# A change to a kernel

A Trainium2 kernel in raw Bass. Each change is traced through the code before it is run; then its result is given, and at the end why.

## The inputs

From the reference program:

~~~python
D_MODEL = 1024
BATCH = 1
SEQ = 256
DEPTH = 1
ATTN_HEADS = 8
ATTN_KV_HEADS = 2
ATTN_GROUP = ATTN_HEADS // ATTN_KV_HEADS
ATTN_HEAD_DIM = 64
ATTN_WIDTH = ATTN_HEADS * ATTN_HEAD_DIM
KV_WIDTH = ATTN_KV_HEADS * ATTN_HEAD_DIM
WINDOW = 128
ATTN_BLOCK = 128
HGRN_HEADS = 4
HGRN_DK = 128
HGRN_DV = 128
HGRN_WIDTH = HGRN_HEADS * HGRN_DK
HGRN_V_WIDTH = HGRN_HEADS * HGRN_DV
HGRN_CHUNK = 32
N_BRANCHES = 2
IN_WIDTH = ATTN_WIDTH + 2 * KV_WIDTH + 2 * HGRN_WIDTH + 2 * HGRN_V_WIDTH + N_BRANCHES * D_MODEL
PEER_HEADS = 8
PEER_N_KEYS = 128
PEER_N_EXPERTS = PEER_N_KEYS * PEER_N_KEYS
PEER_KEY_DIM = 128
PEER_TOPK = 16
PEER_TOKEN_BLOCK = 128
EPS = 1e-6
MASK_VALUE = -1e30
N_MEM = 256
D_MIX = D_MODEL
D_A = D_MIX // 4
D_B = D_MIX // 4
D_C = D_MIX // 2
H_A = 4
H_B = 4
H_C = 4
DH_A = D_A // H_A
DH_B = D_B // H_B
DH_C = D_C // H_C
CHUNK = 128
CONV_B = 31
CONV_C = 4
CONV_F = 3
N_XHEADS = 4
DH_X = D_MODEL // N_XHEADS
D_FF = ((8 * D_MODEL // 3 + 255) // 256) * 256
def setup_inputs(seed=0):
    out = dict(first_inputs(seed))
    for name, value in second_inputs(seed + 1).items():
        if name != "x":
            out[name + "_2"] = value
    return out
def setup_inputs(seed=0):
    import zlib
    import numpy as np
    out = dict(_drawn_inputs(seed))
    spreads = {}
    factors = {'hgrn_lb_logits': 3.351,
     'norm_mix_g_2': 2.989,
     'b_igate_2': 64.0,
     'ln_a_g_2': 8.0,
     'ln_a_b_2': 8.0,
     'conv_b_b_2': 4.061,
     'gn_b_g_2': 8.0,
     'gn_b_b_2': 8.0,
     'conv_c_b_2': 3.574,
     'hn_c_g_2': 7.824,
     'skip_c_2': 8.0,
     'norm_x_g_2': 8.0,
     'norm_mem_g_2': 8.0,
     'norm_ffn_g_2': 11.962,
     'conv_f_b_2': 17.227,
     'final_g_2': 7.844}
    for name, (base, spread) in spreads.items():
        noise = np.random.default_rng([zlib.crc32(name.encode()), seed]).standard_normal(out[name].shape)
        drawn = base * np.exp(spread * noise) if base else spread * noise
        out[name] = __import__('jax').numpy.asarray(drawn.astype(out[name].dtype))
    for name, factor in factors.items():
        out[name] = (out[name] * factor).astype(out[name].dtype)
    return out
~~~

## The kernel

This version passes the check below. Parts that the changes do not touch are left out, as marked.

~~~python
from contextlib import ExitStack
import numpy as np
import concourse.bass as bass
from concourse import mybir
ALU = mybir.AluOpType
ACT = mybir.ActivationFunctionType
F32 = mybir.dt.float32
F32R = mybir.dt.float32r
BF16 = mybir.dt.bfloat16
F16 = mybir.dt.float16
U32 = mybir.dt.uint32
I32 = mybir.dt.int32
AX = mybir.AxisListType.X
P = 128
D = 1024
T = 256
TB = 2
KD = D // P
# ... lines 19 to 23 left out
NRAW = 4
NSPL = 3
# ... lines 26 to 31 stand in the diff
    ("w_in_g", 16),
    ("w_ap", 4),
# ... lines 34 to 49 left out
    ("w_down", 22),
]
# ... lines 52 to 58 stand in the diff
CON2 = [
    ("mean64", 128), ("mean128", 128), ("ones", 128), ("causal", 128), ("sel", 512), ("lng", 256), ("lnb", 256),
# ... lines 61 to 63 left out
def offsets(table):
# ... lines 65 to 69 left out
KOFF, NKEEP = offsets(KEEP)
# ... lines 71 to 74 left out
BASE, NU = {}, 0
for _name, _k in STREAMS:
    BASE[_name] = NU
    NU += _k
def pair_table():
# ... lines 80 to 86 left out
    last, freed, first, n = [], [], {}, {"ev_act": 0, "ev_dve": 0}
    for name, a, b, size, by in stages:
        first[name] = len(last)
# ... lines 90 to 93 left out
    return last, freed, first
# ... lines 95 to 101 stand in the diff
    return BASE["w2_t"] + 6 <= slot < BASE["w2_t"] + 14
# ... lines 103 to 118 left out
U1_STEPS = (1,) * 13 + (2,)
SEMS = """
hi lo_dve lo_pool w acc0 acc1 acc2 ev_act ev_dve
n_sq n_sum n_rstd n_scaled n_scaled0 n_tr n_hi n_lo r_add r_part final half
sig lb_dve lb_act at_bias at_pe at_act at_dve hi_ev hg_pe hg_act hg_dve mg_sum mg_hi mg_lo
sc_pe sc_act rt_pe rt_act rt_dve g_og g_pe g_mul ca_hi ca_lo
wsT wg_hi wg_lo gr_pe gr_act gr_dve ma_pe ma_act ma_dve ma_pool mb_pe mb_act mb_dve mc_pe mc_act mc_dve
# ... lines 126 to 131 stand in the diff
        self.sem, self.n = sem, 0
    def __call__(self, ins):
        self.n += 1
        return ins.then_inc(self.sem, 1)
class Side:
# ... lines 137 to 150 left out
            self.step()
# ... lines 152 to 158 stand in the diff
            return c.enter_context(nc.sbuf_tensor(name, [P, n], dt))
        def sem(name):
            return ctx.enter_context(nc.semaphore(name))
        banks = [ctx.enter_context(nc.psum_tensor(f"bank{i}", [P, 512], F32)) for i in range(8)]
# ... lines 163 to 166 left out
        xres = sb("xres", 2048)
        hTh = sb("hTh", 2048, F32R)
        hTl = sb("hTl", 2048, F32R)
        small = sb("small", 256)
# ... lines 171 to 182 left out
        first_cut = (sb("first_h", 2 * T, F32R), sb("first_l", 2 * T, F32R))
# ... lines 184 to 186 left out
        with ExitStack() as c:
            A2 = sb("A2", 32768, c=c)
        with ExitStack() as c:
            R3 = (sb("R3h", 4096, F32R, c), sb("R3l", 4096, F32R, c))
            A3 = sb("A3", 24576, c=c)
        A4 = sb("A4", 8192)
# ... lines 193 to 198 stand in the diff
        def pick(tile, at, table):
            def f(name, a=0, b=None):
                o, n = table[name]
                return tile[:, at + o + a:at + o + (n if b is None else b)]
            return f
        def t3(ap, a):
            return ap.rearrange("p (a b) -> p a b", a=a)
# ... lines 206 to 213 left out
        def a2(at, n):
            return A2[:, at:at + n]
        at0 = NCON2 + D + 1536
# ... lines 217 to 219 left out
        K_ = pick(keep, 0, KOFF)
        ident = K_("ident")
        hTv = (t3(hTh[:, :], KD), t3(hTl[:, :], KD))
# ... lines 223 to 276 left out
        keys = a2(26112, 2048)
        val = a2(30208, 256)
        idx = a2(30464, 256)
        idxf = a2(30720, 256)
        best = a2(30976, 128)
        posu = a2(31104, 384)
# ... lines 283 to 289 stand in the diff
            return t3((hTh, hTl)[part][:, :], 8)[:, n % 8, :]
        memx = a3(0, 2048)
# ... lines 292 to 298 stand in the diff
        kT2 = t3(memx, 8)
# ... lines 300 to 350 left out
        def pe_program(e):
# ... lines 352 to 358 left out
            def mm(o, l, r, st=True, sp_=True):
                return e.matmul(o, l, r, start=st, stop=sp_, skip_group_check=True)
            def three(o, a, b, start, stop):
                mm(o, a[0], b[0], start, False)
                mm(o, a[0], b[1], False, False)
                return mm(o, a[1], b[0], False, stop)
# ... lines 365 to 443 left out
            def norm_head(j, src, u0, spins):
# ... lines 445 to 451 left out
                bk = 4 + pair[0] % 3
                use(bk)
                spin(spins[2], 7)
                for i in range(2):
                    wv = two(unit(u0 + i), KD)
                    for k in range(KD):
# ... lines 458 to 461 left out
                        ins = three(banks[bk][:, 256 * i:256 * i + 256], [z[:, k, :] for z in wv],
                                    [z[:, k, :] for z in hTv], k == 0, k == KD - 1)
# ... lines 464 to 467 left out
                free[bk] = (s[by], n_ev)
# ... lines 469 to 475 stand in the diff
                    wv = [z.rearrange("p (n k c) -> p n k c", n=per, k=K) for z in unit(i)]
                    for j in range(per):
                        n = u * per + j
                        q = pair[0]
                        bk = 4 + q % 3
                        if n % 2 == 0:
                            use(bk)
# ... lines 483 to 490 stand in the diff
                            by, n_ev = PAIR_FREED[q]
                            free[bk] = (s[by], n_ev)
                            pair[0] += 1
                    ins.then_inc(s["w"], 1)
                    if after:
                        after(u)
                    side.step(steps[(i + 1) % len(steps)])
            def lin_A(u0, src, K, N, bks, ready, pair=True, split=None):
# ... lines 499 to 508 left out
                units = K // per
                for u in range(units - 2 if pair else units):
                    ready(u * per)
                    wv = [t3(z, per) for z in unit(u0 + u)]
                    block(u, 0, wv)
                    mid.step()
                    block(u, 1, wv).then_inc(s["w"], 1)
# ... lines 516 to 523 left out
                block(units - 1, 0, wb).then_inc(s["acc0"], 1)
                if nh == 2:
                    block(units - 2, 1, wa, 0)
                    block(units - 1, 1, wb, 0).then_inc(s["acc1"], 1)
                    if split is not None:
                        for c in range(2):
                            if c:
                                e.wait_ge(s["r_add"], 4 * split + 1)
# ... lines 532 to 543 left out
                    else:
                        block(units - 2, 1, wa, 1).then_inc(s["w"], 1)
                        block(units - 1, 1, wb, 1).then_inc(s["w"], 1)
                else:
                    block(units - 2, 1, wa).then_inc(s["w"], 1)
                    block(units - 1, 1, wb).then_inc(s["w"], 1)
                side.step()
            def attention(blk):
# ... lines 552 to 554 left out
                for h2 in range(4):
                    use(h2)
                    pb = t3(banks[h2][:, :], 2)
# ... lines 558 to 597 left out
            def hgrn_inner(z):
                e.wait_ge(s["hg_dve"], 12)
                bk = (7, 3)[z]
# ... lines 601 to 634 left out
            def hgrn():
# ... lines 636 to 660 left out
                for z in range(2):
                    e.wait_ge(s["hg_act"], 8 + z)
                    use(1 + z)
                    mm(banks[1 + z][:, :], C1("mean128"), h_sq[:, z * 512:(z + 1) * 512]).then_inc(s["hg_pe"], 1)
                    free[1 + z] = (s["hg_dve"], 22 + z)
                yield
            def routing(b):
                for _ in range(29):
                    yield
                e.wait_ge(s["rt_dve"], 4 * b + 2)
                use(b)
                for q, z in enumerate([sel_i[0], sel_i[1], bex]):
                    ins = tr(banks[b][:, q * P:(q + 1) * P], z)
                ins.then_inc(s["rt_pe"], 1)
                free[b] = (s["rt_dve"], 4 * b + 3)
                yield
# ... lines 677 to 684 stand in the diff
                    use(bk)
                    for q in range(OB):
                        for j in range(2):
                            ins = mm(banks[bk][:, q * 64:(q + 1) * 64], o1[:, q // 2, :, q % 2], o2[:, q // 2, j, :, q % 2],
# ... lines 689 to 842 left out
            def cross_scores(h2, b):
                e.wait_ge(s["ev_act"], PAIR_FREED[PAIR["w_xq"] + 2 * h2 + 1][1])
                use(b)
                pb = t3(banks[b][:, :], 2)
# ... lines 847 to 892 left out
            wv = [t3(z, KD) for z in unit(i)]
# ... lines 894 to 896 left out
            wv = [t3(z, KD) for z in unit(i + 1)]
# ... lines 898 to 916 left out
            lin_A(BASE["w_out"], mrg, KD, D, (0, 1, 2, 3), lambda k: e.wait_ge(s["mg_lo"], k // 2 + 1),
# ... lines 918 to 921 left out
            for b in range(TB):
                for g in range(4):
                    e.wait_ge(s["ev_act"], PAIR_FREED[PAIR["w_pq"] + 2 * g + 1][1])
                    use(g)
                    for q in range(4):
                        ins = mm(banks[g][:, q * P:(q + 1) * P], qT[:, 4 * g + q, b * P:(b + 1) * P],
                                 keys[:, (4 * g + q) * P:(4 * g + q + 1) * P])
# ... lines 929 to 938 stand in the diff
                if n == 62:
# ... lines 940 to 942 left out
                both = [n] if n < 126 else [126, 127]
# ... lines 944 to 949 stand in the diff
                                 [z[:, h * 512:(h + 1) * 512] for z in w], m == 0, m == 127)
# ... lines 951 to 957 left out
                else:
                    ins.then_inc(s["acc0"], 1)
                    down(1, 126, 0)
                    down(1, 127, 0).then_inc(s["acc1"], 1)
# ... lines 962 to 968 stand in the diff
            side.lists[0].append(bridge())
# ... lines 970 to 981 left out
            for i in range(2):
                wv = [t3(z, 4) for z in unit(BASE["w2_v"] + i)]
# ... lines 984 to 1024 left out
            lin_A(BASE["w_down"], aF, 22, D, (0, 1, 2, 3), lambda k: e.wait_ge(s["ff_lo"], k + 1), split=4)
        def act_program(e):
# ... lines 1027 to 1029 left out
            def act(o, i, func, **kw):
                return e.activation(o, i, func, **kw)
# ... lines 1032 to 1038 left out
            def squares(src, scratch, b, h):
                o = b * D + h * 512
                act(scratch[:, o:o + 512], src[:, o:o + 512], ACT.Square, scale=float(D ** -0.5),
                    accum_out=small[:, 4 * b + h:4 * b + h + 1]).then_inc(s["n_sq"], 1)
# ... lines 1043 to 1047 left out
            def part_squares(r, scratch):
                for b, h, n in ((0, 0, 512), (0, 1, 512), (1, 0, 512), (1, 1, 256)):
# ... lines 1050 to 1054 left out
                    act(scratch[:, o:o + n], xres[:, o:o + n], ACT.Square, scale=float(D ** -0.5),
                        accum_out=small[:, 4 * b + h:4 * b + h + 1]).then_inc(s["n_sq"], 1)
# ... lines 1057 to 1073 left out
            def lin_T(u0, units, evict, after=None, per=1, steps=(1,)):
                for u in range(units):
                    i = u0 + u
                    hi(i + 2)
                    if (u + 1) * per % 2 == 0:
                        q = pair[0]
                        e.wait_ge(s["w"], i + 1)
                        evict((u + 1) * per - 2, t3(banks[4 + q % 3][:, :], 2))
                        pair[0] += 1
                    if after:
                        after(u)
                    side.step(steps[(i + 1) % len(steps)])
# ... lines 1086 to 1124 left out
            def hgrn():
# ... lines 1126 to 1141 left out
                for b in range(TB):
                    e.wait_ge(s["hg_pe"], b + 3)
                    act(kdT[:, b], t3(banks[b][:, :], 4), ACT.Copy).then_inc(s["hg_act"], 1)
# ... lines 1145 to 1156 left out
                e.wait_ge(own.sem, own.n)
# ... lines 1158 to 1161 left out
                act(yhT[0].rearrange("p a b -> p (a b)"), yo, ACT.Copy).then_inc(s["hg_act"], 1)
                yield
            def late_gates():
# ... lines 1165 to 1170 left out
                for n in range(8):
# ... lines 1172 to 1175 left out
                    e.wait_ge(s["ev_act"], PAIR_FREED[PAIR["w_in_g"] + n][1])
                    act(z, z, ACT.Sigmoid).then_inc(s["sig"], 1)
                    yield
            def routing(b):
                for _ in range(21):
                    yield
                e.wait_ge(s["rt_dve"], 4 * b + 1)
                act(bex, bex, ACT.Exp).then_inc(s["rt_act"], 1)
                yield
                for _ in range(8):
                    yield
# ... lines 1187 to 1199 stand in the diff
                        yield
# ... lines 1201 to 1218 left out
            def gate_rows():
# ... lines 1220 to 1223 left out
                e.wait_ge(own.sem, own.n)
# ... lines 1225 to 1233 left out
            def mixer_a():
# ... lines 1235 to 1237 left out
                act(yT[0][:, 0:2, :], t3(vg, 2), ACT.Copy).then_inc(s["ma_act"], 1)
                side.marks.add("y_a")
                yield
            def mixer_b():
# ... lines 1242 to 1252 left out
                e.wait_ge(own.sem, own.n)
# ... lines 1254 to 1349 left out
            def copy_to(dst, n0=0):
                return lambda n, pb: act(dst[:, n0 + n:n0 + n + 2, :], pb, ACT.Copy).then_inc(s["ev_act"], 1)
# ... lines 1352 to 1356 left out
            act(W(0)[0][:, 0:512], raw[0][:, 0:512], ACT.Copy).then_inc(s["hi_half"], 1)
            e.wait_ge(s_raw[0], 16)
            act(W(0)[0][:, 512:UNIT], raw[0][:, 512:UNIT], ACT.Copy).then_inc(s["hi"], 1)
# ... lines 1360 to 1362 left out
            act(W(1)[0][:, 0:512], raw[1][:, 0:512], ACT.Copy).then_inc(s["hi_half"], 1)
            norm_hi_tiles(0, "g_mix", range(3, 6))
            act(W(1)[0][:, 512:UNIT], raw[1][:, 512:UNIT], ACT.Copy).then_inc(s["hi"], 1)
# ... lines 1366 to 1373 left out
            act(av, banks[6][:, 256:512], ACT.Copy).then_inc(s["ev_act"], 1)
            pair[0] += 1
            def take_in(n, pb):
                dst, func = [(q_s, ACT.Silu), (f_s, ACT.Sigmoid), (hg_s, ACT.Copy)][n // 4]
                act(t3(dst, 4)[:, n % 4:n % 4 + 2, :], pb, func).then_inc(s["ev_act"], 1)
# ... lines 1379 to 1383 left out
            for b in range(TB):
                e.wait_ge(s["w"], BASE["w_in_hi"] + 4)
                act(hi_s[:, b * 512:(b + 1) * 512], banks[5 + b][:, :], ACT.Copy).then_inc(s["hi_ev"], 1)
            def take_gate(n, pb):
                act(ga[:, n:n + 2, :] if n < 8 else gh[:, n - 8:n - 6, :], pb, ACT.Copy).then_inc(s["ev_act"], 1)
# ... lines 1389 to 1393 left out
            def merge_hi(n, pb=None):
                if n:
                    e.wait_ge(s["mg_sum"], n // 2)
                    act(mrg[0][:, n - 2:n, :], ga[:, n - 2:n, :], ACT.Copy).then_inc(s["mg_hi"], 1)
# ... lines 1398 to 1407 left out
            for b in range(TB):
                for g in range(4):
                    e.wait_ge(s["sc_pe"], 4 * b + g + 1)
# ... lines 1411 to 1419 stand in the diff
            side.drain()
            def first_cuts(u):
                if u == 64:
# ... lines 1423 to 1428 stand in the diff
                    side.drain()
                cut_acts(n + 2)
# ... lines 1431 to 1437 stand in the diff
            side.step()
# ... lines 1439 to 1447 left out
            act(wgp[0][:, :], C2("wgate"), ACT.Copy).then_inc(s["wg_hi"], 1)
            def take2(n0):
                def f(n, pb):
# ... lines 1451 to 1454 left out
                    act(dst, pb, func).then_inc(s["ev_act"], 1)
# ... lines 1456 to 1466 left out
            act(vg, banks[4 + pair[0] % 3][:, :], ACT.Gelu).then_inc(s["ev_act"], 1)
# ... lines 1468 to 1530 left out
        def dve_program(e):
# ... lines 1532 to 1534 left out
            def again():
                e.wait_ge(own.sem, own.n)
            def ts(o, i, s1, s2, op0, op1=ALU.bypass):
                if s2 is None:
                    return e.tensor_scalar(o, i, s1, None, op0)
                return e.tensor_scalar(o, i, s1, s2, op0, op1)
            def tt(o, a, b, op):
                return e.tensor_tensor(o, a, b, op)
            def stt(o, a, z, b, op0, op1, **kw):
                return e.scalar_tensor_tensor(o, a, z, b, op0, op1, **kw)
# ... lines 1545 to 1625 left out
            def lin_T(u0, units, evict=None, before=None, per=1, steps=(1,)):
                for u in range(units):
                    i = u0 + u
                    lo(i + 2)
                    if before:
                        before(u)
                    if (u + 1) * per % 2 == 0:
                        q = pair[0]
                        if evict:
                            e.wait_ge(s["w"], i + 1)
                            evict((u + 1) * per - 2, t3(banks[4 + q % 3][:, :], 2))
                        pair[0] += 1
                    side.step(steps[(i + 1) % len(steps)])
# ... lines 1639 to 1691 left out
            def hgrn():
# ... lines 1693 to 1737 left out
                for n in range(7):
                    pb = banks[n % 3]
# ... lines 1740 to 1804 left out
            def routing(b):
# ... lines 1806 to 1829 left out
                tt(t3(bex, 8), bv, bv[:, :, 0:1].to_broadcast([P, 8, 16]), ALU.subtract).then_inc(s["rt_dve"], 1)
# ... lines 1831 to 1851 left out
                tt(t3(bex, 8), t3(bex, 8), scw[:, 392:400].unsqueeze(2).to_broadcast([P, 8, 16]), ALU.mult
                   ).then_inc(s["rt_dve"], 1)
# ... lines 1854 to 1856 left out
                e.tensor_copy(t3(iT[:, :], 3)[:, :, b * P:(b + 1) * P], t3(banks[b][:, 0:384], 3)
                              ).then_inc(s["rt_dve"], 1)
                gt = t3(iT[:, 2 * T + b * P:2 * T + (b + 1) * P], 64)
                e.wait_ge(s["rt_dve"], 4 * b + 3)
# ... lines 1861 to 1863 left out
                own(ts(gt, gt, GATE_UP, None, ALU.mult))
                again()
# ... lines 1866 to 1872 stand in the diff
                o1, o2 = t4(oh1[:, :], OP, P), og[:, :].rearrange("p (m j i r) -> p m j i r", m=OP, j=2, r=2)
# ... lines 1874 to 1880 stand in the diff
                    shape = [P, OP, P, 2]
                    tt(o1, io.unsqueeze(1).to_broadcast(shape), rows.unsqueeze(2).to_broadcast(shape), ALU.is_equal)
                    shape = [P, OP, 64, 2]
                    if G:
                        e.wait_ge(s["g_og"], G)
                    own(tt(eq, io[:, lo64:lo64 + 64, :].unsqueeze(1).to_broadcast(shape),
                           cols_.unsqueeze(2).to_broadcast(shape), ALU.is_equal))
                    shape = [P, OP, 2, 64, 2]
                    again()
# ... lines 1890 to 1913 stand in the diff
                e.wait_ge(s_mem, 32)
# ... lines 1915 to 1940 left out
            def gate_rows():
# ... lines 1942 to 1944 left out
                ts(t0, banks[0][32:36, 0:256], C2("bf")[0:4, :], None, ALU.add).then_inc(s["gr_dve"], 1)
# ... lines 1946 to 1949 left out
                tt(t1, lf, t1, ALU.subtract).then_inc(s["gr_dve"], 1)
# ... lines 1951 to 1973 left out
                ts(t0[:, P:T], pm[:, P:T], -1.0, mm_[:, P - 1:P], ALU.mult, ALU.add).then_inc(s["gr_dve"], 1)
# ... lines 1975 to 2061 left out
            def mixer_c():
# ... lines 2063 to 2094 left out
                for h in range(4):
                    e.wait_ge(s["hd_act"], 11 + h)
                    pb = banks[h]
# ... lines 2098 to 2174 left out
            for b, landed in enumerate([s_in, s_in2]):
                e.wait_ge(landed, 16)
                o = b * D + 512
                stt(scr[:, o:o + 512], xres[:, o:o + 512], 1.0 / D, xres[:, o:o + 512], ALU.mult, ALU.mult,
                    accum_out=small[:, 4 * b + 1:4 * b + 2]).then_inc(s["x_sq"], 1)
# ... lines 2180 to 2185 left out
            tt(l[:, 0:512], raw[0][:, 0:512], h[:, 0:512].bitcast(F32), ALU.subtract).then_inc(s["lo_dve"], 1)
# ... lines 2187 to 2190 left out
            tt(l[:, 512:UNIT], raw[1][:, 512:UNIT], h[:, 512:UNIT].bitcast(F32), ALU.subtract).then_inc(s["lo_dve"], 1)
# ... lines 2192 to 2196 left out
            tt(lbs[:, 8:12], l1, lbs[:, 0:4], ALU.subtract).then_inc(s["lb_dve"], 1)
# ... lines 2198 to 2216 left out
            def merge_a(n, pb):
                e.wait_ge(s["sig"], 3 + n // 2)
                tt(ga[:, n:n + 2, :], ga[:, n:n + 2, :], pb, ALU.mult).then_inc(s["ev_dve"], 1)
            def merge_h(n, pb):
                e.wait_ge(s["sig"], 7 + n // 2)
                tt(gh[:, n:n + 2, :], gh[:, n:n + 2, :], pb, ALU.mult).then_inc(s["ev_dve"], 1)
# ... lines 2223 to 2239 left out
            e.wait_ge(s_rest, 16)
# ... lines 2241 to 2261 stand in the diff
            lin_T(BASE["w_xk"], 6)
# ... lines 2263 to 2265 left out
            tt(wgp[1][:, :], C2("wgate"), wgp[0][:, :].bitcast(F32), ALU.subtract).then_inc(s["wg_lo"], 1)
# ... lines 2267 to 2327 left out
            e.wait_ge(s["n_rstd"], 16)
            z = xres[:, D + 512:2 * D]
            stt(z, z, small[:, 6:7], gfin2[:, 512:D], ALU.mult, ALU.mult).then_inc(s["final"], 1)
        def pool_program(e):
            side = Side()
            own = Own(s["own_pool"])
            def lo(i):
                if i < NU and LOW[i][0] == "lo_pool":
                    e.wait_ge(s["hi"], i + 1)
                    h, l = W(i)
                    e.tensor_tensor(l, raw[i % NRAW][:, :], h.bitcast(F32), ALU.subtract).then_inc(s["lo_pool"], 1)
            def rstd(r, blocks=range(TB)):
                for b in blocks:
# ... lines 2341 to 2349 stand in the diff
                e.tensor_tensor(hq, hq, mhalf.to_broadcast([P, 8]), ALU.pow).then_inc(s["hd_pool"], 1)
# ... lines 2351 to 2357 left out
            def mem_norm():
                for _ in range(4):
                    yield
                rstd(2)
# ... lines 2362 to 2367 stand in the diff
            h, l = W(0)
            e.tensor_tensor(l[:, 512:UNIT], raw[0][:, 512:UNIT], h[:, 512:UNIT].bitcast(F32), ALU.subtract
# ... lines 2370 to 2386 left out
            units(BASE["u"], 128)
            for n in range(128):
# ... lines 2389 to 2396 stand in the diff
            rstd(4)
# ... lines 2398 to 2415 left out
            e.wait_ge(s["r_add"], 19)
            e.tensor_tensor(xg[:, D:D + 512], xres[:, D:D + 512], gfin2[:, 0:512], ALU.mult).then_inc(s["f_xd"], 1)
            rstd(7, (1,))
        def sp_program(e):
            def fetch(i):
# ... lines 2421 to 2428 left out
                e.dma_start(raw[i % NRAW][:, :], wdram[name][k]).then_inc(s_raw[i % NRAW], 16)
            def fetch_to(i):
                while at[0] < min(i, NU):
                    fetch(at[0])
                    at[0] += 1
            at = [0]
            e.dma_start(xres[:, 0:D], x[0:P, :]).then_inc(s_in, 16)
            e.dma_start(xres[:, D:2 * D], x[P:2 * P, :]).then_inc(s_in2, 16)
            e.dma_start(keep[:, 0:NFIRST], keep_d[:, 0:NFIRST]).then_inc(s_keep, 16)
            name, k = UNITS[0]
            e.dma_start(raw[0][:, 0:512], wdram[name][k][:, 0:512]).then_inc(s_w0, 16)
            e.dma_start(raw[0][:, 512:UNIT], wdram[name][k][:, 512:UNIT]).then_inc(s_raw[0], 16)
            at[0] = 1
            fetch_to(2)
            e.dma_start(keep[:, NFIRST:NKEEP], keep_d[:, NFIRST:NKEEP]).then_inc(s_rest, 16)
            e.dma_start(A1[:, c0_at:c0_at + NCON0], con0_d).then_inc(s_con0, 16)
            e.dma_start(A1[:, c1_at:c1_at + NCON1], con1_d).then_inc(s_con1, 16)
# ... lines 2446 to 2461 stand in the diff
            e.dma_start(gfin2, gf2_d.partition_broadcast(P)).then_inc(s_gf2, 16)
            fetch_to(NU)
# ... lines 2464 to 2467 left out
            e.dma_start(out[P:2 * P, 512:D], xres[:, D + 512:2 * D]).then_inc(s_out, 16)
# ... lines 2469 to 2491 left out
def shape_constants():
# ... lines 2493 to 2498 left out
    return {
        "ident": np.eye(P), "mean128": np.full((P, P), 1.0 / 128),
        "mean64": (i[:, None] // 64 == i[None, :] // 64) / 64.0, "ones": np.ones((P, P)), "dist": dist,
        "wmask": np.where((dist >= 0) & (dist < P), 0.0, NEG),
# ... lines 2503 to 2508 stand in the diff
    per = UNIT // (K * P)
    a = w.reshape(K, P, N, P).transpose(2, 1, 0, 3)
    return np.ascontiguousarray(a.reshape(N // per, per, P, K * P).transpose(0, 2, 1, 3).reshape(N // per, P, -1))
def tiles_A(w):
    K, N = w.shape[0] // P, w.shape[1]
# ... lines 2514 to 2524 left out
def layout(a):
# ... lines 2526 to 2570 left out
    for name, table, off, n in (("keep", KEEP, KOFF, NKEEP), ("con0", CON0, OFF0, NCON0), ("con1", CON1, OFF1, NCON1),
                                ("con2", CON2, OFF2, NCON2)):
        o[name] = fill(off, n, {k: v[k] for k, _ in table})
    o["keys"] = np.ascontiguousarray(a["peer_keys"][0].transpose(3, 1, 0, 2).reshape(P, 2048))
    o["w2c"] = np.concatenate([a[n][0].transpose(1, 0, 2).reshape(P, 512)
# ... lines 2576 to 2581 stand in the diff
    import concourse.bacc as _bacc
    from concourse import mybir as _mybir
# ... lines 2584 to 2587 left out
    arrays = {"x": _np.ascontiguousarray(a["x"][0]), "mem": _np.ascontiguousarray(a["mem_2"][0])}
    arrays.update(o)
    arrays.update(s)
    aps = {k: nc.dram_tensor(f"in_{k}", list(z.shape), _mybir.dt.float32, kind="ExternalInput").ap()
# ... lines 2592 to 2597 stand in the diff
~~~

## The check

Each version is built for the chip and then run in the instruction-level simulator with its race detector on. The run must end, and the outputs must be finite and agree with the reference within bounds. A version can fail by a data race, a semaphore race, a deadlock, NaN or inf, wrong values, a read of memory that it has not written, or a refusal by the build. The simulator fills memory that was never written with NaN and refuses most reads of bytes that still belong to an earlier tile.

## Change 1, to the kernel above

~~~diff
--- before.py
+++ after.py
@@ -26,6 +26,16 @@
 OB = 8
 OP = OB // 2
 GATE_UP = 2.0 ** 15
+NG = 32
+NJ = P // NG
+NPK = P // NJ
+TD = T - NG
+NGRP = TD // OB
+EARLY = 12
+G_DENSE = 70
+REP_AT, GATHER_AT, DOT_AT = 38, 44, 48
+GATHER_V, ACC_V = 56, 60
+MEM_AT = 81
 STREAMS = [
     ("w_in_t", 18),
     ("w_in_hi", 4),
@@ -52,7 +62,7 @@
 KEEP = [
     ("ident", 128), ("g_mix", 8), ("g_ffn", 8), ("g_mix2", 8), ("g_x2", 8), ("g_mem2", 8), ("g_ffn2", 8),
     ("iota", 128), ("iota16", 16),
-    ("cfw", 66), ("cfb", 22),
+    ("cfw", 66), ("cfb", 22), ("pick", NG),
 ]
 CON1 = [("hmask", 128), ("mean128", 128), ("reset", 1024), ("lb", 8), ("g_hgrn", 1), ("sinks", 8)]
 CON0 = [("dist", 256), ("wmask", 256)]
@@ -95,7 +105,8 @@
 PAIR_LAST, PAIR_FREED, PAIR = pair_table()
 def on_pool(i):
     slot = i - 2
-    if BASE["u"] <= slot < BASE["u"] + 62:
+    z = slot - BASE["u"]
+    if 0 <= z < GATHER_AT or (GATHER_AT <= z < 62 or 72 <= z < DOT_AT + 2 * NPK) and z % 2:
         return True
     if slot == BASE["w_xk"] or i in (BASE["w_pq"] + 1, BASE["w_up"] + 1):
         return True
@@ -126,6 +137,7 @@
 hd_pe hd_act hd_dve hd_pool mask xv_ev cr_pe cr_act cr_dve
 ff_a ff_c ff_g ff_h ff_lo
 own_act own_dve own_pool zeros x_sq hi_half lo_half lo_first f_xg f_xd f_act hd_mask
+pk_idx pk_used pk_act
 """.split()
 class Own:
     def __init__(self, sem):
@@ -152,7 +164,8 @@
     def until(self, mark):
         while mark not in self.marks:
             self.step()
-def build(nc, x, mem, wdram, keep_d, con0_d, con1_d, con2_d, keys_d, w2c_d, gf_d, gf2_d, out):
+def build(nc, x, mem, wdram, keep_d, con0_d, con1_d, con2_d, keys_d, w2c_d, gf_d, gf2_d,
+          gffn_d, utab, out):
     ctx = ExitStack()
     with ctx:
         def sb(name, n, dt=F32, c=ctx):
@@ -193,6 +206,8 @@
         R4 = (sb("R4h", 5632, F32R), sb("R4l", 5632, F32R))
         s = {n: sem(f"s_{n}") for n in SEMS}
         s_raw = [sem(f"s_raw{i}") for i in range(NRAW)]
+        s_pick = [sem(f"s_pick{i}") for i in range(6)]
+        s_gffn = sem("s_gffn")
         s_in, s_in2, s_keep, s_con0, s_con1, s_con2, s_keys, s_w2c, s_gf, s_gf2, s_mem, s_out, s_w0, s_rest = (
             sem(n) for n in ("s_in", "s_in2", "s_keep", "s_con0", "s_con1", "s_con2", "s_keys", "s_w2c", "s_gf", "s_gf2",
                              "s_mem", "s_out", "s_w0", "s_rest"))
@@ -283,7 +298,17 @@
         posf = a2(31488, 256)
         bex = scw[:, 256:384]
         sel_i = [scw[:, 0:128], scw[:, 128:256]]
-        acts = t3(A2[:, :], P)
+        acts = t3(A2[:, 0:P * TD], P)
+        hrep = a2(31744, 1024)
+        pk_acc = hrep
+        pk_idx = small[:, 16:16 + NPK].bitcast(U32)
+        pk_gate, pk_dot, pk_co, pk_f = (small[:, o:o + NPK] for o in (48, 80, 112, 144))
+        def pk_slot(g):
+            return g % 3 if g < EARLY else 3 + g % 3
+        def pk_buf(g):
+            return a2((26112, 27136, 16896, 28672, 29696, 30720)[pk_slot(g)], 1024)
+        def pk_landed(g):
+            return s_pick[pk_slot(g)], 16 * ((g if g < EARLY else g - EARLY) // 3 + 1)
         def cut(part, n):
             if n < 2:
                 return t3(first_cut[part][:, :], 2)[:, n, :]
@@ -292,7 +317,7 @@
         mscr = a3(2048, 2048)
         yT = two(sub(R3, 0, 2048), 8)
         mT = two(sub(R3, 2048, 4096), 8)
-        assert 8192 + at0 + 2048 <= 256 * 61 and 8192 + at0 + 4096 <= 256 * 72
+        assert 8192 + at0 + 2048 <= TD * 70 and 8192 + at0 + 4096 <= TD * 79
         C2 = pick(A3, 0, OFF2)
         gfin = A3[:, NCON2:NCON2 + D]
         wc = A3[:, NCON2 + D:NCON2 + D + 1536].rearrange("p (q h e) -> p q h e", q=3, h=4)
@@ -469,7 +494,7 @@
                 pair[0] += 1
             def normed(j):
                 return lambda k: e.wait_ge(s["n_lo"], 8 * j + 2 * (k // 2) + 2) if k % 2 == 0 else None
-            def lin_T(u0, units, src, K, first=None, after=None, steps=(1,)):
+            def lin_T(u0, units, src, K, first=None, after=None, steps=(1,), c0=0):
                 per = KD // K
                 for u in range(units):
                     i = u0 + u
@@ -483,8 +508,8 @@
                         for k in range(K):
                             if n == 0 and first:
                                 first(k)
-                            ins = three(banks[bk][:, (n % 2) * 256:(n % 2 + 1) * 256], [z[:, j, k, :] for z in wv],
-                                        [z[:, k, :] for z in src], k == 0, k == K - 1)
+                            ins = three(banks[bk][:, (n % 2) * 256:(n % 2 + 1) * 256 - c0], [z[:, j, k, :] for z in wv],
+                                        [z[:, k, c0:T] for z in src], k == 0, k == K - 1)
                             if 2 * (j * K + k + 1) == KD:
                                 mid.step()
                         if n % 2:
@@ -677,8 +702,8 @@
             def gates(half):
                 o1 = t4(oh1[:, :], OP, P)
                 o2 = og[:, :].rearrange("p (m j i r) -> p m j i r", m=OP, j=2, r=2)
-                for g in range(T // OB):
-                    G = 32 * half + g
+                for g in range(NGRP):
+                    G = NGRP * half + g
                     bk = gate_bank(half, g)
                     yield
                     e.wait_ge(s["g_og"], G + 1)
@@ -929,10 +954,11 @@
                     ins.then_inc(s["sc_pe"], 1)
                     free[g] = (s["sc_act"], 4 * b + g + 1)
             side.lists[0] += [routing(0), routing(1)]
-            lin_T(BASE["u"], 62, hTv, KD, steps=U1_STEPS)
+            lin_T(BASE["u"], 62, hTv, KD, steps=U1_STEPS, c0=NG)
             side.drain()
+            lin_T(BASE["u"] + 62, G_DENSE - 62, hTv, KD, c0=NG)
             side.lists[0] += [gates(0), gates(1)]
-            lin_T(BASE["u"] + 62, 66, hTv, KD)
+            lin_T(BASE["u"] + G_DENSE, P - G_DENSE, hTv, KD, c0=NG)
             for i in range(4):
                 use(i)
             for n in range(128):
@@ -944,6 +970,10 @@
                 wv = [unit(BASE["v"] + m) for m in both]
                 for m in both:
                     e.wait_ge(s["ca_lo"], m + 1)
+                if m == 127:
+                    e.wait_ge(s["pk_used"], 2 * NPK)
+                    for h in range(2):
+                        mm(banks[h][0:NG, :], K_("pick"), pk_acc[:, h * 512:(h + 1) * 512], False, False)
                 def down(b, m, h):
                     w = wv[m - both[0]]
                     return three(banks[2 * b + h][:, :], [cut(z, m)[:, b * P:(b + 1) * P] for z in range(2)],
@@ -962,7 +992,7 @@
                     down(1, 126, 1).then_inc(s["w"], 1)
                     down(1, 127, 1).then_inc(s["w"], 1)
                 side.step()
-                if n == 72:
+                if n == MEM_AT:
                     side.lists[0].append(mem_norm())
             for i in range(4):
                 free[i] = (s["r_add"], 4 + i + 1)
@@ -1187,13 +1217,13 @@
             def cut_acts(n):
                 if n > 127:
                     return
-                e.wait_ge(s["g_mul"], 32 if n < 64 else 64)
+                e.wait_ge(s["g_mul"], NGRP if n < 64 else 2 * NGRP)
                 if n >= 2:
                     e.wait_ge(s["w"], BASE["v"] + max(n - 7, 0))
-                act(cut(0, n), acts[:, n, :], ACT.Copy).then_inc(s["ca_hi"], 1)
+                act(cut(0, n)[:, NG:T], acts[:, n, :], ACT.Copy).then_inc(s["ca_hi"], 1)
             def mem_norm():
                 e.wait_ge(s_mem, 32)
-                e.wait_ge(s["ca_lo"], 72)
+                e.wait_ge(s["ca_lo"], 79)
                 for b in range(TB):
                     for h in range(2):
                         squares(memx, mscr, b, h)
@@ -1411,9 +1441,11 @@
                     act(sc_store[b][:, g * 512:(g + 1) * 512], banks[g][:, :], ACT.Copy).then_inc(s["sc_act"], 1)
             def gelu(n0):
                 def f(n, pb):
-                    if 256 * (n0 + n + 2) > 15872:
+                    if TD * (n0 + n + 2) > 15872:
                         e.wait_ge(s["rt_dve"], 8)
-                    act(acts[:, n0 + n:n0 + n + 2, :], pb, ACT.Gelu).then_inc(s["ev_act"], 1)
+                    if TD * (n0 + n + 2) > 16896:
+                        e.wait_ge(s["pk_used"], EARLY)
+                    act(acts[:, n0 + n:n0 + n + 2, :], pb[:, :, 0:TD], ACT.Gelu).then_inc(s["ev_act"], 1)
                 return f
             side.lists[0] += [routing(0), routing(1)]
             lin_T(BASE["u"], 62, gelu(0), steps=U1_STEPS)
@@ -1423,6 +1455,8 @@
                     cut_acts(0)
                     cut_acts(1)
             lin_T(BASE["u"] + 62, 66, gelu(62), first_cuts)
+            e.wait_ge(s["pk_used"], NPK)
+            act(pk_co, pk_dot, ACT.Gelu).then_inc(s["pk_act"], 1)
             for n in range(128):
                 hi(BASE["v"] + n + 2)
                 if n == 62:
@@ -1431,7 +1465,7 @@
                 if n == 126:
                     continue
                 side.step()
-                if n == 72:
+                if n == MEM_AT:
                     side.lists[0].append(mem_norm())
             side.lists[0].append(bridge())
             hi(BASE["w_xk"] + 2)
@@ -1866,7 +1900,46 @@
                 own(e.tensor_copy(g2[:, :, 0, :], gt))
                 again()
                 tt(g2[:, :, 1, :], gt, g2[:, :, 0, :], ALU.subtract).then_inc(s["rt_dve"], 1)
-                yield
+                if b == 0:
+                    for j in range(NJ):
+                        q, z = slice(NG * j, NG * j + NG), slice(NPK * j, NPK * j + NPK)
+                        own(stt(pk_f[q, :], sel_i[1][0:NG, z], float(P), sel_i[0][0:NG, z], ALU.mult, ALU.add))
+                        own(e.tensor_copy(pk_gate[q, :], bex[0:NG, z]))
+                    again()
+                    e.tensor_copy(pk_idx, pk_f).then_inc(s["pk_idx"], 1)
+                yield
+            def rep_h(j):
+                q = slice(NG * j, NG * j + NG)
+                if j == 0:
+                    e.wait_ge(s_gffn, 16)
+                    e.wait_ge(s["r_add"], 4)
+                    e.wait_ge(s["n_rstd"], 3)
+                own(stt(hrep[q, :], xres[0:NG, 0:D], small[0:NG, 2:3], hrep[q, :], ALU.mult, ALU.mult))
+            def pick_u(u):
+                if REP_AT <= u < REP_AT + 2 * NJ and (u - REP_AT) % 2 == 0:
+                    rep_h((u - REP_AT) // 2)
+                g, r = divmod(u - DOT_AT, 2)
+                if r == 0 and 0 <= g < NPK:
+                    if g == 0:
+                        again()
+                    e.wait_ge(*pk_landed(g))
+                    z = pk_buf(g)
+                    stt(z, z, 1.0, hrep, ALU.mult, ALU.mult, accum_out=pk_dot[:, g:g + 1]).then_inc(s["pk_used"], 1)
+            def pick_v(n):
+                if n == ACC_V - 2:
+                    e.wait_ge(s["pk_act"], 1)
+                    own(tt(pk_co, pk_co, pk_gate, ALU.mult))
+                i, r = divmod(n - ACC_V, 2)
+                if r == 0 and 0 <= i < NPK:
+                    e.wait_ge(*pk_landed(NPK + i))
+                    again()
+                    z, c = pk_buf(NPK + i), pk_co[:, i:i + 1]
+                    if i == 0:
+                        ins = ts(pk_acc, z, c, None, ALU.mult)
+                    else:
+                        e.wait_ge(s["pk_used"], NPK + i)
+                        ins = stt(pk_acc, z, c, pk_acc, ALU.mult, ALU.add)
+                    ins.then_inc(s["pk_used"], 1)
             def gates(half):
                 lo64 = 64 * half
                 e.wait_ge(s["rt_dve"], 8)
@@ -1874,7 +1947,7 @@
                 eq, io = t4(og_eq[:, :], OP, 64), t3(iota_b[:, :], P)
                 gv = gate2[:, :].rearrange("p (m j r) -> p m j r", j=2, r=2)
                 def build(g):
-                    G, t = 32 * half + g, g * OB
+                    G, t = NGRP * half + g, NG + g * OB
                     if G:
                         e.wait_ge(s["g_pe"], G)
                     rows, cols_ = (z[:, t:t + OB].rearrange("p (m r) -> p m r", r=2) for z in (row_b, col_b))
@@ -1890,24 +1963,29 @@
                     tt(o2, eq.unsqueeze(2).to_broadcast(shape),
                        gv[:, t // 2:t // 2 + OP, :, :].unsqueeze(3).to_broadcast(shape), ALU.mult).then_inc(s["g_og"], 1)
                 def weigh(g):
-                    G, t = 32 * half + g, g * OB
+                    G, t = NGRP * half + g, g * OB
                     e.wait_ge(s["ev_act"], PAIR_FREED[PAIR["u"] + 31 + 32 * half][1])
                     e.wait_ge(s["g_pe"], G + 1)
                     sl = acts[:, lo64:lo64 + 64, t:t + OB]
                     stt(sl, banks[gate_bank(half, g)][:, :].rearrange("p (t i) -> p i t", t=OB), 1.0 / GATE_UP, sl,
                         ALU.mult, ALU.mult).then_inc(s["g_mul"], 1)
-                for g in range(T // OB):
+                for g in range(NGRP):
                     if g:
                         weigh(g - 1)
                     build(g)
                     yield
                     yield
-                weigh(T // OB - 1)
+                weigh(NGRP - 1)
             def cut_acts(n):
                 if n > 127:
                     return
                 e.wait_ge(s["ca_hi"], n + 1)
-                tt(cut(1, n), acts[:, n, :], cut(0, n).bitcast(F32), ALU.subtract).then_inc(s["ca_lo"], 1)
+                if n == 2:
+                    for z in (hTh, hTl):
+                        own(e.memset(t3(z[:, :].bitcast(F32), 8)[:, :, 0:NG], 0.0))
+                    again()
+                tt(cut(1, n)[:, NG:T], acts[:, n, :], cut(0, n)[:, NG:T].bitcast(F32), ALU.subtract
+                   ).then_inc(s["ca_lo"], 1)
             def mem_norm():
                 for _ in range(4):
                     yield
@@ -2241,21 +2319,27 @@
             own(e.tensor_copy(banks[7][:, 0:16], K_("iota16")))
             own(e.tensor_copy(t3(iota_b[:, :], P), K_("iota").unsqueeze(2).to_broadcast([P, P, 2])))
             side.lists[0] += [routing(0), routing(1)]
-            lin_T(BASE["u"], 62, steps=U1_STEPS)
+            lin_T(BASE["u"], 62, before=pick_u, steps=U1_STEPS)
             side.drain()
+            lin_T(BASE["u"] + 62, G_DENSE - 62, before=lambda u: pick_u(u + 62))
             side.lists[0] += [gates(0), gates(1)]
-            lin_T(BASE["u"] + 62, 66)
+            lin_T(BASE["u"] + G_DENSE, P - G_DENSE, before=lambda u: pick_u(u + G_DENSE))
+            for z in first_cut:
+                own(e.memset(t3(z[:, :].bitcast(F32), 2)[:, :, 0:NG], 0.0))
+            again()
             cut_acts(0)
             cut_acts(1)
+            e.wait_ge(s["w"], BASE["v"])
             for n in range(128):
                 lo(BASE["v"] + n + 2)
                 if n == 62:
                     side.drain()
+                pick_v(n)
                 cut_acts(n + 2)
                 if n == 126:
                     continue
                 side.step()
-                if n == 72:
+                if n == MEM_AT:
                     side.lists[0].append(mem_norm())
             side.lists[0].append(bridge())
             side.step()
@@ -2341,9 +2425,23 @@
                     st = small[:, 4 * b:4 * b + 4]
                     e.wait_ge(s["n_sum"], 2 * r + b + 1)
                     e.tensor_tensor(st[:, 2:3], st[:, 3:4], mhalf, ALU.pow).then_inc(s["n_rstd"], 1)
+            def gather(g):
+                if g == 0:
+                    e.wait_ge(s["pk_idx"], 1)
+                if g == EARLY:
+                    e.wait_ge(s["rt_dve"], 8)
+                if g >= 3 and not EARLY <= g < EARLY + 3:
+                    e.wait_ge(s["pk_used"], g - 2)
+                table, i = (utab, g) if g < NPK else (vtab, g - NPK)
+                e.indirect_dma_start(out=pk_buf(g), out_offset=None, in_=table,
+                                     in_offset=bass.IndirectOffsetOnAxis(ap=pk_idx[:, i:i + 1], axis=0)
+                                     ).then_inc(s_pick[pk_slot(g)], 16)
             def units(u0, n, steps=(1,)):
                 for i in range(u0, u0 + n):
                     lo(i + 2)
+                    g, r = divmod(i - BASE["u"] - GATHER_AT, 2)
+                    if r == 0 and 0 <= g < NPK:
+                        gather(g)
                     side.step(steps[(i + 1) % len(steps)])
             def mixer_c():
                 e.wait_ge(s["hd_dve"], 7)
@@ -2362,6 +2460,7 @@
                 yield
             e.memset(zero_b[:, :], 0.0).then_inc(s["zeros"], 1)
             own(e.memset(mhalf, -0.5))
+            vtab = wdram["v"].rearrange("n p d -> (n p) d")
             e.wait_ge(own.sem, own.n)
             rstd(0)
             e.wait_ge(s["hi"], 1)
@@ -2389,8 +2488,11 @@
                 lo(BASE["v"] + n + 2)
                 if n == 126:
                     continue
+                i, r = divmod(n - GATHER_V, 2)
+                if r == 0 and 0 <= i < NPK:
+                    gather(NPK + i)
                 side.step()
-                if n == 72:
+                if n == MEM_AT:
                     side.lists[0].append(mem_norm())
             lo(BASE["w_xk"] + 2)
             rstd(3)
@@ -2446,16 +2548,17 @@
             fetch_to(BASE["w_pq"] + 6)
             e.wait_ge(s["w"], BASE["w_pq"])
             e.dma_start(keys, keys_d).then_inc(s_keys, 16)
-            fetch_to(BASE["v"] + 66)
-            e.wait_ge(s["w"], BASE["v"] + 61)
-            e.wait_ge(s["ca_lo"], 61)
+            e.dma_start(hrep, gffn_d.partition_broadcast(P)).then_inc(s_gffn, 16)
+            fetch_to(BASE["v"] + 75)
+            e.wait_ge(s["w"], BASE["v"] + 70)
+            e.wait_ge(s["ca_lo"], 70)
             for b in range(TB):
                 e.dma_start(memx[:, b * D:(b + 1) * D], mem[b * P:(b + 1) * P, :]).then_inc(s_mem, 16)
-            fetch_to(BASE["v"] + 72)
+            fetch_to(BASE["v"] + 81)
             e.dma_start(A3[:, NCON2:NCON2 + D], gf_d.partition_broadcast(P)).then_inc(s_gf, 16)
-            fetch_to(BASE["v"] + 78)
+            fetch_to(BASE["v"] + 87)
             e.dma_start(A3[:, NCON2 + D:NCON2 + D + 1536], w2c_d).then_inc(s_w2c, 16)
-            fetch_to(BASE["v"] + 84)
+            fetch_to(BASE["v"] + 93)
             e.dma_start(A3[:, 0:NCON2], con2_d).then_inc(s_con2, 16)
             fetch_to(BASE["w_up"] + 6)
             e.wait_ge(s["r_add"], 16)
@@ -2503,6 +2606,7 @@
         "hmask": causal & (i[:, None] // 32 == i[None, :] // 32), "causal": causal, "sel": sel.reshape(4, 512),
         "iota": np.broadcast_to(np.arange(P), (P, P)), "iota16": np.broadcast_to(np.arange(16), (P, 16)),
         "reset": np.broadcast_to(np.arange(1024) % 32 != 0, (P, 1024)),
+        "pick": i[:, None] % NG == np.arange(NG)[None, :],
     }
 def tiles_T(w):
     K, N = w.shape[0] // P, w.shape[1] // P
@@ -2576,6 +2680,8 @@
                                for n in ("w_q_c_2", "w_k_c_2", "w_v_c_2")], 1)
     o["gf"] = a["norm_final_g"]
     o["gf2"] = a["final_g_2"]
+    o["gffn"] = a["norm_ffn_g"][0]
+    o["utab"] = np.ascontiguousarray(a["peer_u"][0].reshape(P, P, D).transpose(1, 0, 2)).reshape(P * P, D)
     return s, o
 def kernel(**inputs):
     import numpy as _np
@@ -2592,6 +2698,6 @@
            for k, z in arrays.items()}
     out = nc.dram_tensor("out", [T, D], _mybir.dt.float32, kind="ExternalOutput").ap()
     build(nc, aps["x"], aps["mem"], {k: aps[k] for k in s}, aps["keep"], aps["con0"], aps["con1"], aps["con2"],
-          aps["keys"], aps["w2c"], aps["gf"], aps["gf2"], out)
+          aps["keys"], aps["w2c"], aps["gf"], aps["gf2"], aps["gffn"], aps["utab"], out)
     r = _run(nc, [{f"in_{k}": z for k, z in arrays.items()}], core_ids=[0])
     return r.results[0]["out"].reshape(1, T, D)
~~~

### Trace

1. The hunks in diff order.
 - Constants: NG=32, NJ=4, NPK=32, TD=224, NGRP=28, plus unit positions.
 - KEEP gains `pick`, 32 columns.
 - `on_pool` moves some low cuts between Pool and DVE.
 - Semaphores added: `pk_idx`, `pk_used`, `pk_act`, six `s_pick`, `s_gffn`.
 - `acts` shrinks to [P,128,224]. `hrep`/`pk_acc` sit at A2 31744, with six 1024-wide gather buffers and `small` columns 16 to 175.
 - The A2/A3 overlap assert moves to tiles 70 and 79.
 - PE: `lin_T` takes `c0`, the gates loop 28 groups, and a `pick` matmul enters banks 0 and 1.
 - ACT: cuts cover columns 32:256, Gelu gets new waits, and `pk_co` is added.
 - DVE: index build, `rep_h`, `pick_u`, `pick_v` and zero memsets.
 - Pool: `gather`. SP: the `hrep` load and shifted fetches. Host: `pick`, `gffn`, `utab`.

2. Dense part. Does PSUM hold unwritten columns that are later read? `banks[bk][:, (n % 2) * 256:(n % 2 + 1) * 256 - c0]` writes 0:224 and 256:480 from `z[:, k, c0:T]`, which has 224 columns. The Gelu reads `pb[:, :, 0:TD]`, the same 224. Closed by that slice.

3. Gates. The token offset on the gate side is `t = NG + g * OB`, from 32 to 248. On the `acts` side it is `g * OB`, from 0 to 216. For g=27, `gv` takes 124:128 of 128. The DVE list starts at u=70, with two yields per group: `weigh(27)` runs on step 57, at u=126. The old count was step 65 from u=62, also u=126. ACT's first cut waits `g_mul` 28 after its own hi for that unit, so DVE is not held by it. The second half ends with count 56, matching `2 * NGRP`. No cycle appears.

4. Gather semaphores. Gather 0 uses slot 0, target 16. Gather 3 is slot 0, target 32, behind `pk_used` 1. Gather 11 is slot 2, target 64. Gather 12 is slot 3, target 16, behind `rt_dve` 8. Gather 15 is slot 3, target 32, behind `pk_used` 13, reached by dot 12. Gather 32 is slot 5, behind 30, and dot 29 was slot 5's last reader. Gather 63 is slot 3, behind 61. Each slot has its own semaphore and one DMA in flight, as the Trainium skill asks for DMA counts. Closed by `e.wait_ge(s["pk_used"], g - 2)`.

5. Can these waits lock? Pool reaches gather 11 at u=66 and needs dot 8, which DVE issues at u=64. ACT first needs `pk_used` 12 when 224·(n+2) > 16896, at 76 tiles; dot 11 is issued by DVE at u=70. Gather 12 at Pool u=68 needs both routings, which DVE drains after u=61. The Pool low cuts needed up to there come before it. In the v phase, gather 63 at n=118 needs accumulation 28, issued at n=112. No cycle.

6. Buffer overlap. Early slots at 26112, 27136 and 16896 are overwritten by Gelu only past 16896, after `pk_used` 12. Late slots begin at 28672 = 128·224, the end of `acts`, and finish at 31744, where `hrep` begins. Full definitions of the routing scratch near 16896 are left out, so slot 2's earlier owner cannot be settled, nor can other users of `small`.

7. A3 aliasing. The old assert gives at0 ≤ 5376. The new one needs at0 ≤ 15680 − 10240 = 5440 and at0 ≤ 17696 − 12288 = 5408. Both hold. SP waits `ca_lo` 70 and ACT waits 79, the same tile counts.

8. Index build. `stt(pk_f[q, :], sel_i[1][0:NG, z], float(P), sel_i[0][0:NG, z], ...)` has both SBUF inputs at partition 0 and the output at 0, 32, 64 or 96. The inputs agree. The copy into `pk_gate[q, :]` has one tensor input. The index is column·128 + row, matching the transposed `utab` and `(n p)` of v. `again()` precedes the conversion to U32. This closes.

9. `rep_h`, j = 0 to 3, called at u = 38, 40, 42, 44. The line is `stt(hrep[q, :], xres[0:NG, 0:D], small[0:NG, 2:3], hrep[q, :], ALU.mult, ALU.mult)`. Data order is sound: `s_gffn` 16, `r_add` 4 and `n_rstd` 3 precede the first read, and `rstd(2)` rewrites column 2 only after n=81. Are the operands legal for DVE?
 - j=0: `xres` starts at partition 0, `small` at 0, `hrep` at 0. Legal.
 - j=1: `q = slice(32, 64)`. The first tensor input and the pointer scalar start at 0; the second tensor input, `hrep[32:64]`, starts at 32.
 - j=2 and j=3: the second input starts at 64 and 96.
 All three inputs are SBUF tensors. The Trainium skill's Vector page states that the compiler back end compares the start partitions of the SBUF inputs, pointer scalar included, of `scalar_tensor_tensor` and refuses with NCC_IBIR297 when they differ. The instruction is exactly of that kind, and three of four copies differ. It is emitted unconditionally, since `pick_u` is the `before` of the first 62 units.

10. Could this form escape the check? The stated exception is a pointer scalar in PSUM; here `small` is an `sb` tensor. `hrep` is A2, made by `sb`, so not PSUM. The output is not what differs: the mismatch lies between inputs. Nothing printed copies `xres` to partition 32 first. The same page also describes such two-quadrant inputs as able to hang the chip with a later Vector instruction.

11. The other new DVE forms. The dot uses `z` and `hrep` from partition 0. `pick_v` uses `z`, `c` and `pk_acc` from partition 0; each accumulation waits `pk_used` 32+i. `pk_co` times `pk_gate` is at 0. Only `rep_h` breaks the rule.

12. Zero columns. `first_cut` columns 0:32 are memset before `ca_lo` 1. All eight hT slots are zeroed at n == 2, after `w` reaches BASE v, so PE has finished reading hT. ACT writes only 32:256. PE waits `ca_lo`. Closed.

13. The `pick` matmul accumulates [32,512] into banks 0 and 1 after `pk_used` 64, with start False. Bits of quadrant 0 were set by tile 0, so it adds. Operands are `keep` and A2, both F32. Closed.

14. Weighing. Synchronisation, slot counts and index layout trace cleanly where printed. The one definite fault is `rep_h` with j ≥ 1: SBUF inputs of one `scalar_tensor_tensor` at partition 0 and at 32, 64 or 96. It is met when the kernel is built, before any schedule matters. The forecast is a refusal by the build. The remaining doubt is whether the check's build applies that back-end verification; the unseen owners of slot 2 and of `small` are lesser doubts.

Verdict before the run: the build refuses it (chance of passing: 15 in 100).

### Result

The version passed the check. It also gave the right result on a Trainium2 chip.

## Why change 1 passed

A near version failed with a data race:

~~~text
RaceCondition: Single-core race (core 0)
WRITE(A3) without proper synchronization with prior op READ(A2) which is DVE instruction #969, but this WRITE is only synchronized with DVE instructions through #968. The current op is SDMA packets on HWDGE queue of SP (qSPDynamicHW) engines 0,1,2,3,4,5,6,7,8,9,10,11,12,13,14,15 (#273 on engine 0).
Prior Instruction I-13786 : DVE TensorTensor wait:S[s_ca_hi]>=62 out=[dt.float32r@hTl_set+1312:[[2048, 128], [1, 224]]] in=[dt.float32@A2_set+13664:[[32768, 128], [1, 224]], dt.float32@hTh_set+1312:[[2048, 128], [1, 224]]] op=AluOpType.subtract  update:S[s_ca_lo]++1
[cut]
~~~

From that version to this one (the hunks that bear on the fault; 5 others are left out):

~~~diff
--- before.py
+++ after.py
@@ -317,5 +318,5 @@
         yT = two(sub(R3, 0, 2048), 8)
         mT = two(sub(R3, 2048, 4096), 8)
-        assert 8192 + at0 + 2048 <= 256 * 61 and 8192 + at0 + 4096 <= 256 * 72
+        assert 8192 + at0 + 2048 <= TD * 70 and 8192 + at0 + 4096 <= TD * 79
         C2 = pick(A3, 0, OFF2)
         gfin = A3[:, NCON2:NCON2 + D]
@@ -1223,5 +1224,5 @@
             def mem_norm():
                 e.wait_ge(s_mem, 32)
-                e.wait_ge(s["ca_lo"], 72)
+                e.wait_ge(s["ca_lo"], 79)
                 for b in range(TB):
                     for h in range(2):
@@ -2549,14 +2550,14 @@
             e.dma_start(keys, keys_d).then_inc(s_keys, 16)
             e.dma_start(hrep, gffn_d.partition_broadcast(P)).then_inc(s_gffn, 16)
-            fetch_to(BASE["v"] + 66)
-            e.wait_ge(s["w"], BASE["v"] + 61)
-            e.wait_ge(s["ca_lo"], 61)
+            fetch_to(BASE["v"] + 75)
+            e.wait_ge(s["w"], BASE["v"] + 70)
+            e.wait_ge(s["ca_lo"], 70)
             for b in range(TB):
                 e.dma_start(memx[:, b * D:(b + 1) * D], mem[b * P:(b + 1) * P, :]).then_inc(s_mem, 16)
-            fetch_to(BASE["v"] + 72)
+            fetch_to(BASE["v"] + 81)
             e.dma_start(A3[:, NCON2:NCON2 + D], gf_d.partition_broadcast(P)).then_inc(s_gf, 16)
-            fetch_to(BASE["v"] + 78)
+            fetch_to(BASE["v"] + 87)
             e.dma_start(A3[:, NCON2 + D:NCON2 + D + 1536], w2c_d).then_inc(s_w2c, 16)
-            fetch_to(BASE["v"] + 84)
+            fetch_to(BASE["v"] + 93)
             e.dma_start(A3[:, 0:NCON2], con2_d).then_inc(s_con2, 16)
             fetch_to(BASE["w_up"] + 6)
~~~

The riskiest place is the A3 overlay on A2. `acts` tiles shrink from 256 to 224 columns, so a higher tile number now covers the same address. `memx` ends at A2 column 8192+at0+2048, and SP loads it while later tiles are still being read.

The near version kept `e.wait_ge(s["ca_lo"], 61)` and the assert's `256 * 61`. 61 tiles of 224 end at 13664, not 15616. Its message names that column: `A2_set+13664` with count 224 is tile 61, read by DVE I-13786 (wait `s_ca_hi` ≥ 62), while the A3 write was ordered only through DVE #968. In the kernel before the change, 256-column tiles made 61 enough.

This version waits for 70: 224·70 = 15680, and the assert requires `memx` to end by then, so at0 ≤ 5440. The scratch `mscr` has its own wait, `e.wait_ge(s["ca_lo"], 79)`: 224·79 = 17696, so at0 ≤ 5408. The earlier assert already gave at0 ≤ 5376. The deciding rule comes from the code and the message: a write over aliased columns must wait for the last tile that reads them. No message shows the `mscr` race on its own (not run).

The trace in hindsight. Steps 9 and 10, and the forecast that step 14 draws from them, went wrong on `stt(hrep[q, :], xres[0:NG, 0:D], small[0:NG, 2:3], hrep[q, :], ...)`. The operands do start in different quadrants for j ≥ 1, and the skill's Vector page says the compiler back end refuses that with NCC_IBIR297. The forecast assumed that this check's build applies it, a point that step 14 named as a doubt and did not check. The build accepted the kernel and the chip gave the right result, so this build did not apply that refusal; the passing version contains these instructions.

Step 10 also raised the hang without running the same page's model. Scalar `small` starts at 0 and `hrep[q, :]` at 32, 64 or 96, both SBUF, so `hold_next` holds the next Vector instruction and no pair is exposed. That much was computable from the printed code.

Step 5 slips: accumulation 28 is issued at n = 60+56 = 116, not 112, still before gather 63 at 118. Step 11 says that each accumulation waits for `pk_used` 32+i, but the first, i = 0, has no such wait: it is ordered through `e.wait_ge(s["pk_act"], 1)`, which ACT signals only after `pk_used` 32. Step 7 did reach the decisive bounds and they stand, though it did not name the SP wait as the riskiest line.

To carry over. When a tile's width changes inside an aliased buffer, recompute every wait count and assert that turns tile numbers into addresses. For a Vector instruction with SBUF inputs in different quadrants, also run the page's hold and hang model, since this build accepted a form the page says the back end refuses.
